# A change to a kernel

A Trainium2 kernel in raw Bass. Each change is traced through the code before it is run; then its result is given, and at the end why.

## The inputs

From the reference program:

~~~python
D_MODEL = 2048
BATCH = 1
SEQ = 128
DEPTH = 1
DEC_BATCH = 1
DEC_SEQ = 512
PAST_LEN = 256
GRID_W = 64
N_HEADS = 16
N_KV_HEADS = 4
HEAD_DIM = 128
Q_GROUP = N_HEADS // N_KV_HEADS
ATTN_WIDTH = N_HEADS * HEAD_DIM
KV_WIDTH = N_KV_HEADS * HEAD_DIM
WINDOW = 128
BLOCK = 128
CONV_WIDTH = D_MODEL // 2
CONV_KERNEL = 31
N_EXPERTS = 16
D_EXPERT = D_MODEL // 2
EC_FACTOR = 2
ROPE_BASE = 10000.0
EPS = 1e-6
N_MOD = 6
NEG = -1e30
SPLITS = (2 * CONV_WIDTH,
          2 * CONV_WIDTH + ATTN_WIDTH,
          2 * CONV_WIDTH + ATTN_WIDTH + KV_WIDTH,
          2 * CONV_WIDTH + ATTN_WIDTH + 2 * KV_WIDTH,
          2 * CONV_WIDTH + ATTN_WIDTH + 2 * KV_WIDTH + D_MODEL)
IN_COLS = 2 * CONV_WIDTH + ATTN_WIDTH + 2 * KV_WIDTH + 2 * D_MODEL
kernel_name = "hybrid_diffusion_conformer_swa_ec_step"
_drawn_inputs = setup_inputs
def setup_inputs(seed: int = 0) -> dict:
    key = jax.random.key(seed)
    ks = jax.random.split(key, 32)
    f32 = jnp.float32
    nrm = lambda k, shp, s: jax.random.normal(k, shp, f32) * s
    D = D_MODEL
    return {
        "x_prompt": nrm(ks[0], (BATCH, SEQ, D), 1.0),
        "x_sample": nrm(ks[1], (DEC_BATCH, DEC_SEQ, D), 1.0),
        "c": nrm(ks[2], (DEC_BATCH, D), 1.0),
        "cache_k": nrm(ks[3], (DEC_BATCH, DEPTH, PAST_LEN, N_KV_HEADS, HEAD_DIM), 1.0),
        "cache_v": nrm(ks[4], (DEC_BATCH, DEPTH, PAST_LEN, N_KV_HEADS, HEAD_DIM), 1.0),
        "c_ctx": nrm(ks[5], (D,), 1.0),
        "w_ada": nrm(ks[6], (DEPTH, D, N_MOD * D), 0.5 * D ** -0.5),
        "b_ada": nrm(ks[7], (DEPTH, N_MOD * D), 0.01),
        "norm1_g": 1.0 + nrm(ks[8], (DEPTH, D), 0.01),
        "w_in": nrm(ks[9], (DEPTH, D, IN_COLS), D ** -0.5),
        "conv_dw": nrm(ks[10], (DEPTH, CONV_KERNEL, CONV_WIDTH), CONV_KERNEL ** -0.5),
        "conv_dw_b": nrm(ks[11], (DEPTH, CONV_WIDTH), 0.01),
        "conv_ln_g": 1.0 + nrm(ks[12], (DEPTH, CONV_WIDTH), 0.01),
        "conv_ln_b": nrm(ks[13], (DEPTH, CONV_WIDTH), 0.01),
        "w_conv_out": nrm(ks[14], (DEPTH, CONV_WIDTH, D), CONV_WIDTH ** -0.5),
        "attn_sink": nrm(ks[15], (DEPTH, N_HEADS), 0.5),
        "w_attn_out": nrm(ks[16], (DEPTH, ATTN_WIDTH, D), ATTN_WIDTH ** -0.5),
        "w_out": nrm(ks[17], (DEPTH, D, D), D ** -0.5),
        "norm2_g": 1.0 + nrm(ks[18], (DEPTH, D), 0.01),
        "w_router": nrm(ks[19], (DEPTH, D, N_EXPERTS), D ** -0.5),
        "b_router": nrm(ks[20], (DEPTH, N_EXPERTS), 0.01),
        "w_exp_gate": nrm(ks[21], (DEPTH, N_EXPERTS, D, D_EXPERT), D ** -0.5),
        "w_exp_up": nrm(ks[22], (DEPTH, N_EXPERTS, D, D_EXPERT), D ** -0.5),
        "w_exp_down": nrm(ks[23], (DEPTH, N_EXPERTS, D_EXPERT, D), D_EXPERT ** -0.5),
        "final_norm_g": 1.0 + nrm(ks[24], (D,), 0.01),
    }
def setup_inputs(seed=0):
    import zlib
    import numpy as np
    out = dict(_drawn_inputs(seed))
    spreads = {}
    factors = {'cache_k': 6.151,
     'cache_v': 5.115,
     'b_ada': 4.327,
     'norm1_g': 5.971,
     'conv_dw_b': 8.0,
     'conv_ln_g': 8.0,
     'conv_ln_b': 8.0,
     'attn_sink': 8.0,
     'norm2_g': 8.0,
     'b_router': 8.0,
     'final_norm_g': 5.661}
    for name, (base, spread) in spreads.items():
        noise = np.random.default_rng([zlib.crc32(name.encode()), seed]).standard_normal(out[name].shape)
        drawn = base * np.exp(spread * noise) if base else spread * noise
        out[name] = __import__('jax').numpy.asarray(drawn.astype(out[name].dtype))
    for name, factor in factors.items():
        out[name] = (out[name] * factor).astype(out[name].dtype)
    return out
~~~

## The kernel

This version passes the check below. Parts that the changes do not touch are left out, as marked.

~~~python
import concourse.bass as bass
from concourse import mybir
from concourse.alu_op_type import AluOpType as ALU
F32 = mybir.dt.float32
F32R = mybir.dt.float32r
U32 = mybir.dt.uint32
ACT = mybir.ActivationFunctionType
AX = mybir.AxisListType.X
ds = bass.ds
D = 2048
KT = D // 128
NL = 512
NC = 128
N = NL + NC
# ... lines 15 to 18 left out
CT = CW // 128
TAPS = 31
PAD = TAPS // 2
NE = 16
FT = (D // 2) // 128
CAPL, CAPC = 2 * NL // NE, 2 * NC // NE
CAP = CAPL + CAPC
# ... lines 26 to 28 left out
HALF = N // 2
ZW = PAD + NL + 2 * PAD + NC + PAD
CO = ZW - 2 * PAD
UNIT = 2048
RAW, SPL = 4, 2
A1, QN, GN, SN, TN, CN, ON = 2 * KT, 24, 16, 32, 16, 8, 16
ADA = 6 * KT
U = 4
US = 8
G_Q = A1 - 2
LAG = 4
G_S = A1 + 2
KH = KT // 2
# ... lines 42 to 47 left out
G_T = G_S + 3 * SN
G_C = G_T + TN
G_O = G_C + CN
G_E = G_O + ON
CREDIT = SPL
CONDW = 62
SLOTS = CAP
PIECES = 2 * KT + 2 * FT
# ... lines 56 to 64 stand in the diff
    return j // 2 + (KT if j % 2 else 0)
def raw_use(first, stride, body, i, k):
    at = first + stride * k
    return at % RAW, at // RAW + i * (body * stride // RAW)
def build(nc, a, out):
    def sem(name):
        return nc.alloc_semaphore(name)
# ... lines 72 to 78 left out
    def at(name, shape, dtype, offset):
        offset = (offset + 31) // 32 * 32
        names[name] = nc.alloc_sbuf_tensor_at(name, shape, dtype, offset=offset)
        size = 4
        for x in shape[1:]:
            size *= x
        assert offset + size <= Z0, (name, offset + size)
        return names[name], offset + size
# ... lines 87 to 104 left out
    ident, o = at("ident", [128, 128], F32, o)
# ... lines 106 to 122 left out
    nrm, _ = at("nrm", [128, 4, 8], F32, o - 2 * N * 4)
# ... lines 124 to 126 left out
    att8, _ = at("att8", [128, 8, N], F32, o)
# ... lines 128 to 156 left out
    t3s, _ = at("t3s", [128, KH, HALF], F32, R0)
    t3lo, o = at("t3lo", [128, KH, HALF], F32R, R0)
    t1hi, o = at("t1hi", [128, KH, HALF], F32R, o)
    t1s, _ = at("t1s", [128, KH, HALF], F32, o)
    t1lo, o = at("t1lo", [128, KH, HALF], F32R, o)
    t2hi, o = at("t2hi", [128, KH, HALF], F32R, o)
    t2s, _ = at("t2s", [128, KH, HALF], F32, o)
# ... lines 164 to 166 left out
    hls, _ = at("hls", [128, KT, N], F32, X0 + KT * N * 4)
# ... lines 168 to 175 left out
    ls1, _ = at("ls1", [128, 672], F32, Y0 + CT * ZW * 4)
    ls2, _ = at("ls2", [128, 672], F32, Y0 + CT * ZW * 4 + 2688)
    ls3, _ = at("ls3", [128, 672], F32, Y0 + CT * ZW * 4 + 2 * 2688)
    lq, _ = at("lq", [128, 2, 672], F32, Y0 + CT * ZW * 4 + 3 * 2688)
    ON0 = Y0 + 2 * CT * N * 4 + (CT * ZW - CT * N) * 4
    gscrow, o = at("gscrow", [128, 2, D], F32, Y0)
# ... lines 182 to 184 left out
    xst, o = at("xst", [128, 2, 5, 128], F32, o)
    zst, o = at("zst", [128, 2, 5, 128], F32, o)
    cprod, _ = at("cprod", [128, 2, NE, KT], F32, o - N * 4)
    wrg, o = at("wrg", [128, 2, KT, NE], F32, o)
# ... lines 189 to 195 stand in the diff
    rstat, o = at("rstat", [128, 4, 5], F32, o)
    assert o <= SMALL - 512, (o, SMALL)
    stage, o = at("stage", [128, 3, 2, KT], F32, ON0 + 6 * N * 4)
    rowsb, o = at("rowsb", [96, 128], F32, o)
    assert o <= ON0 + 2 * D * 4
    lgt, o = at("lgt", [128, 256], F32, Y0)
    lg5, o = at("lg5", [128, 5, NE], F32, o)
    sm5b, o = at("sm5b", [128, 5], F32, o)
    rs16, o = at("rs16", [128, 5, 16], F32, o)
    work, o = at("work", [16, N], F32, o)
# ... lines 206 to 226 stand in the diff
    fst, o = at("fst", [128, 5, 8], F32, o)
    assert o <= R0 + 2 * UNIT * 4
    pu = nc.alloc_psum_tensor("pu", [128, 4, 512], F32)
    ps = nc.alloc_psum_tensor("ps", [128, 2, 512], F32)
    pt = nc.alloc_psum_tensor("pt", [128, 2, 512], F32)
    def dr(name, shape):
        return nc.dram_tensor(name, shape, F32).ap()
    qT_d, kT_d = dr("q_rot", [NH, 128, N]), dr("k_rot", [NKV, 128, N])
    v_d = dr("v_tok", [NKV, 128, 5, HD])
    at_d = dr("att", [NH, 128, N])
    zr_d = dr("glu_rows", [CT, 128, N])
    b12_d = nc.dram_tensor("kept_block", [2, 128, KH, HALF], F32R).ap()
# ... lines 239 to 245 stand in the diff
    hi_ready, lo_ready = sem("hi_ready"), sem("lo_ready")
    dense_mm = sem("dense_mm")
    psum_free = [sem("psum_free0"), sem("psum_free1")]
# ... lines 249 to 251 left out
    slot_loaded = [sem(f"slot_loaded{i}") for i in range(ERING)]
# ... lines 253 to 284 left out
    rows_stored, gscrow_loaded, slots_loaded = sem("rows_stored"), sem("gscrow_loaded"), sem("slots_loaded")
    rt_loaded, wrg_made, cst_sum, cst_mm = sem("rt_loaded"), sem("wrg_made"), sem("cst_sum"), sem("cst_mm")
    post_tr, post_mm, x_turned, z_turned = sem("post_tr"), sem("post_mm"), sem("x_turned"), sem("z_turned")
    acc_stored, z_stored = [sem("acc_stored0"), sem("acc_stored1")], [sem("z_stored0"), sem("z_stored1")]
# ... lines 289 to 297 stand in the diff
    st_mm, sp_hi, sp_lo = sem("st_mm"), sem("sp_hi"), sem("sp_lo")
    s_made, e1_made, combined = sem("s_made"), sem("e1_made"), sem("combined")
    t_made, t_hi, t_lo = sem("t_made"), sem("t_hi"), sem("t_lo")
    kept, zrow_stored, zt_loaded = sem("kept"), [sem("zrow_stored0"), sem("zrow_stored1")], sem("zt_loaded")
    blk_loaded, b12_loaded = slot_loaded[4:8], kept
# ... lines 303 to 307 left out
    def used_slot(n):
        return 16 if n < 4 else 16 * PAIRS if n < 8 else 0
# ... lines 310 to 314 left out
    ON_MM = CREDIT + QN + GN + SN + TN + 2 * CN
# ... lines 316 to 334 left out
    def keys_of(j):
        lo, hi = max(0, j - 1), min(NL // 128, j + 2)
        return lo, hi
    def sync_program(sp):
        def load(src, slot, use, first=False):
            if not first:
                sp.wait_ge(raw_freed[slot], 2 * use)
            sp.dma_start(raw[:, slot, :], src).then_inc(raw_loaded[slot], 16)
        sp.dma_start(cond[:, :, :], a["cond"]).then_inc(cond_loaded, 16)
        for c in range(4):
            sp.dma_start(xin[:, 4 * c:4 * c + 4, :], a["x"][:, 4 * c:4 * c + 4, :]).then_inc(slot_loaded[c], 16)
        for d in range(2):
            sp.dma_start(wfirst[:, d, :], a["w_in"][d]).then_inc(first_loaded[d], 16)
# ... lines 348 to 351 left out
        def load_block(u, b, at_):
            d, h = NKV + 2 * u + b // 2, b % 2
            sp.dma_start(blk[at_], a["w_in"][d][:, KH * 128 * h:KH * 128 * h + KH * 128]).then_inc(blk_loaded[at_], 16)
        sp.wait_ge(h_lo, KT)
        for u in range(PLAIN + 1):
            for n, b in enumerate((0, 2, 1, 3)):
                if u:
                    sp.wait_ge(sp_lo, 4 * (u - 1) + n + 1)
                load_block(u, b, b)
        for v in range(1, FAST):
            sp.wait_ge(sp_lo, product(v - 1, 3) + 1)
            load_block(PLAIN + v, 0, place(v, 0))
            sp.wait_ge(sp_lo, product(v - 1, 4) + 1)
            sp.wait_ge(s_made, 4 * v)
            load_block(PLAIN + v, 2, place(v, 2))
            sp.wait_ge(sp_lo, product(v - 1, 5) + 1)
            load_block(PLAIN + v, 3, 3)
            sp.wait_ge(sp_lo, product(v - 1, 6) + 1)
            load_block(PLAIN + v, 1, place(v, 1))
        sp.wait_ge(st_mm, product(FAST - 1, 2) + 1)
        for i in range(SN // US):
            for k in range(US):
                slot, use = raw_use(G_S, 3, US, i, k)
                load(a["w_in"][i * US + (QN + GN + k)], slot, use)
                for b in range(2):
                    at_ = G_S + 3 * k + 1 + b
                    if i == 0 and k == 0 and b == 1:
                        sp.wait_ge(st_mm, product(FAST - 1, 3) + 1)
                    load(a["w_ada"][i * (2 * US) + (A1 + 2 * k + b)], at_ % RAW, at_ // RAW + i * (3 * US // RAW))
        for name, first, n in (("w_attn_out", G_T, TN), ("w_conv_out", G_C, CN), ("w_out", G_O, ON)):
            with sp.Fori(0, n // U) as i:
                for k in range(U):
                    load(a[name][i * U + k], *raw_use(first, 1, U, i, k))
        def expert_unit(e, j):
            sp.dma_start(ering[:, (j + LEAD) % ERING, :],
                         a["w_experts"][e * EU + j]).then_inc(slot_loaded[(j + LEAD) % ERING], 16)
        for j in range(EU):
            if j < ERING - LEAD:
                sp.wait_ge(raw_freed[j], 2 * ((G_E + RAW - 1 - j) // RAW))
            if j == ERING - LEAD:
                sp.wait_ge(dense_mm, ON_MM + ON)
# ... lines 393 to 407 stand in the diff
        for q in range(5):
            for h in range(2):
                sp.wait_ge(fin_vec, MM_ALL + 2 * q + h + 1)
                sp.wait_ge(fin_act, MM_ALL + 2 * q + h + 1)
                sp.dma_start(out["y"][8 * h:8 * h + 8, :, 128 * q:128 * q + 128].rearrange("k p n -> p k n"),
                             fout[:, q, 8 * h:8 * h + 8, :]).then_inc(fin_stored, 16)
        sp.wait_ge(fin_stored, 16 * 10)
    def pool_program(pool):
        def settle():
            pool.sem_inc(passed, 1)
        pool.memset(ident[:, :], 0.0).then_inc(const_made, 1)
        pool.memset(ones[:, :], 1.0 / D).then_inc(const_made, 1)
# ... lines 420 to 423 left out
        for dst, name in ((bada, "b_ada"), (norms, "norms"), (taps, "taps"), (convp, "convp"),
                          (sinks, "sinks")):
            pool.dma_start(dst[:], a[name]).then_inc(small_loaded, 16)
# ... lines 427 to 434 left out
        def rotate(n, dst, state=None, stored=0):
# ... lines 436 to 444 left out
            pool.dma_start(dst, rbs[:, :]).then_inc(rope_stored, 16)
# ... lines 446 to 449 left out
        for n, src in enumerate((hhi, hlo)):
            pool.dma_start(b12_d[n], src[:, 0:KH, HALF:N]).then_inc(kept, 16)
# ... lines 452 to 539 left out
        pool.dma_start(rows_d[:, :], rowsb[:, :]).then_inc(rows_stored, 16)
        def load_x(t):
            pool.dma_start(xres[:, t % 3, :], a["x"][:, t, :]).then_inc(x_res[t % 3], 16)
        pool.wait_ge(dense_mm, ON_MM)
        for t in range(3):
            load_x(t)
        pool.dma_start(wr[:, :, :], a["w_router"]).then_inc(rt_loaded, 16)
        pool.wait_ge(rows_stored, 16)
        pool.dma_start(gscrow[:, :, :].rearrange("p s n -> p (s n)"),
# ... lines 549 to 558 stand in the diff
            if t + 3 < ON:
                pool.wait_ge(post_mm, t + 1)
# ... lines 561 to 581 stand in the diff
            if e + 1 < NE:
# ... lines 583 to 598 stand in the diff
    RV_RSTD = 7
# ... lines 600 to 606 stand in the diff
            if read is not None:
                pe.wait_ge(mod_ready, read)
            for kt in range(KT):
                g = 32 * (kt % 4)
                last = nc.tensor.matmul(bank[g:g + 32, 0:128], condw[:, kt, 30 - 2 * u:62 - 2 * u],
                                        raw[:, slot, kt * 128:kt * 128 + 128], start=u == 0 and kt < 4,
                                        stop=kt >= KT - 4, skip_group_check=True)
            last.then_inc(raw_freed[slot], 2)
# ... lines 615 to 618 left out
        def dense(d, p, dk, pk, hi, lo, k0, k1, off, kts):
            for kt in range(k0, k1):
                w = off + kt * 128
                for c in range(2):
                    o = pu[:, 2 * pk + c, 0:HALF]
                    cols = slice(c * HALF, c * HALF + HALF)
# ... lines 625 to 628 left out
            if k1 == kts:
                last.then_inc(dense_mm, 1)
# ... lines 631 to 634 left out
        def mean_over_channels(src, dst, width, signal):
# ... lines 636 to 638 left out
            last.then_inc(signal, 1)
        pe.sem_inc(dense_mm, CREDIT)
        pe.sem_inc(att_qk, 10)
        pe.sem_inc(att_pv, 1)
        pe.sem_inc(att_tr, 1)
# ... lines 644 to 690 left out
        def half_product(g, out, form, first):
            right, rest = half(form, True), half(form, False)
            for k in range(KH):
                w = slice(128 * k, 128 * k + 128)
                nc.tensor.matmul(out, bhi[:, g % 3, w], right[:, k, :], start=first and k == 0, stop=False,
                                 skip_group_check=True)
                nc.tensor.matmul(out, bhi[:, g % 3, w], rest[:, k, :], start=False, stop=False, skip_group_check=True)
                last = nc.tensor.matmul(out, blo[:, g % 2, w], right[:, k, :], start=False, stop=k == KH - 1,
                                        skip_group_check=True)
# ... lines 700 to 777 left out
        def pv(i, n):
            h, j = STEPS[n]
            lo, hi = keys_of(j)
# ... lines 781 to 788 left out
        def opening(c, k0, k1):
            for at_ in range(k0, k1):
# ... lines 791 to 793 left out
                w, cols, o = slice(128 * kt, 128 * kt + 128), slice(c * HALF, c * HALF + HALF), pu[:, c, 0:HALF]
# ... lines 795 to 799 left out
        for i in range(SN // US):
            for k in range(US):
# ... lines 802 to 804 left out
                parts = max(2, len(steps))
# ... lines 806 to 816 left out
                for x in range(parts):
# ... lines 818 to 827 left out
                    if x < 2:
                        at_ = G_S + 3 * k + 1 + x
# ... lines 830 to 872 left out
        def post(t):
# ... lines 874 to 886 left out
            for q in range(5):
                g, c = 32 * (q % 4), 128 * (q // 4)
                last = nc.tensor.matmul(pt[g:g + NE, 1, c:c + 128], wrg[:, q // 4, t, :],
                                        xres[:, t % 3, 128 * q:128 * q + 128], start=t == 0 and q < 4, stop=t == ON - 1,
                                        skip_group_check=True)
# ... lines 892 to 899 left out
        pe.wait_ge(res_sum, ON)
# ... lines 901 to 905 left out
        nc.tensor.matmul(pu[:, 0, 0:128], lgt[:, 0:128], ident[:, :], start=True, stop=True, skip_group_check=True)
        last = nc.tensor.matmul(pu[:, 0, 128:160], lgt[:, 128:256], ident[:, 0:32], start=False, stop=True,
                                skip_group_check=True)
        last.then_inc(rt_pe, 1)
        pe.wait_ge(x_turned, ON)
        pe.wait_ge(z_turned, ON)
        pe.wait_ge(rt_vec, RV_AFF)
        for q in range(5):
# ... lines 914 to 924 stand in the diff
                                           ident[0:SLOTS, 0:SLOTS])
# ... lines 926 to 956 stand in the diff
                if j == 16:
                    hid_turn(2 * e + 2, TURNS * e + 5, 1)
                if following and 18 <= j < 22:
                    slots_turn(j - 18, 4 * e + (j - 18 + 5), TURNS * e + (j - 12), j % 2)
# ... lines 961 to 974 left out
    def scalar_program(act):
        def split_hi(slot, use, d, dk):
            act.wait_ge(raw_loaded[slot], 16 * (use + 1))
            act.wait_ge(dense_mm, d_done(d))
            nc.scalar.copy(whi[:, dk, :], raw[:, slot, :]).then_inc(hi_ready, 1)
            act.wait_ge(hi_ready, d + 1)
            act.sem_inc(raw_freed[slot], 1)
        def ada_read_out(slot, use, bank, row):
            act.wait_ge(raw_freed[slot], 2 * use + 2)
            nc.scalar.copy(row, bank[:, 0:128]).then_inc(ada_read, 1)
        for freed in (att_exp, att_pt, att_out):
            act.sem_inc(freed, 1)
        act.wait_ge(const_made, 4)
        act.wait_ge(cond_loaded, 16)
        nc.scalar.activation(condw[:, :, 30:32], cond[:, :, :], ACT.Silu).then_inc(cond_ready, 1)
        for kt in range(KT):
            act.wait_ge(slot_loaded[kt // 4], 16)
# ... lines 992 to 994 left out
        def first_hi(d):
            act.wait_ge(first_loaded[d], 16)
            nc.scalar.copy(whi[:, d, :], wfirst[:, d, :]).then_inc(hi_ready, 1)
# ... lines 998 to 1041 left out
        def sum_hi(v, n):
            g, src = product(v, n), stmp[:, :] if n == 2 else blk[home(v, n)]
# ... lines 1044 to 1129 left out
        def softmax(i, n):
            h, j = STEPS[n]
            lo, hi = keys_of(j)
# ... lines 1133 to 1145 left out
        def turned(i, n):
            h, j = STEPS[n]
            lo, hi = keys_of(j)
# ... lines 1149 to 1160 left out
        def stage_s(i):
            def next_unit(k):
                slot, use, d2 = ahead(i, k, US, G_S, 3, QN + GN, SN, G_T)
                split_hi(slot, use, d2, k % 2)
            for k in range(US):
# ... lines 1166 to 1169 left out
                parts = max(2, len(steps))
                for x in range(parts):
# ... lines 1172 to 1174 left out
                    if k == US - 1 and x == 1:
                        at_ = G_S + 3 * k + 1 + x
# ... lines 1177 to 1211 left out
        def ln_swish():
            act.wait_ge(ln_c, LN_RSTD)
            for m in range(CT):
# ... lines 1215 to 1217 left out
                row = lt2 if m % 2 else lt1
# ... lines 1219 to 1225 left out
                nc.scalar.copy(ahi[:, m, :], row[:, 0:N]).then_inc(ln_hi, 1)
# ... lines 1227 to 1231 left out
        for t in range(TN):
            act.wait_ge(dense_mm, D_T + t + 1 + CREDIT)
# ... lines 1234 to 1240 left out
        for m in range(KT):
            act.wait_ge(mix_sum, m + 1)
            nc.scalar.copy(hhi[:, m, :], (lt2 if m % 2 else lt1)[:, 0:N]).then_inc(mix_hi, 1)
# ... lines 1244 to 1247 left out
        def tokens_out(t):
            act.wait_ge(post_tr, t + 1)
            if t >= 2:
                act.wait_ge(acc_stored[t % 2], 16 * (t // 2))
            nc.scalar.copy(xst[:, t % 2, :, :], flat).then_inc(x_turned, 1)
        for t in range(ON):
# ... lines 1254 to 1259 left out
            finish_split(t, D_T + TN + CN, G_O, None, ON)
        tokens_out(ON - 1)
        act.wait_ge(post_mm, ON)
        act.wait_ge(wrg_made, 2)
        for g, w in ((0, 256), (64, 128)):
            last = nc.scalar.copy(lgt[g:g + NE, 0:w], pt[g:g + NE, 1, 0:w])
        last.then_inc(lgt_made, 1)
        act.wait_ge(rt_vec, 2)
# ... lines 1268 to 1302 stand in the diff
            nc.scalar.activation(fst[:, 2, q0:q1], fst[:, 4, q0:q1], ACT.Sqrt).then_inc(fin_root, 1)
        with act.Fori(0, NE - 1) as e:
            expert(e, True)
        expert(NE - 1, False)
        nc.scalar.activation(fst[:, 4, 7:8], ones[:, 0:1], ACT.Sqrt)
        for h in range(2):
            for q in range(5):
                act.wait_ge(slot_loaded[5 * h + q], 32 * NE + 16 + used_slot(5 * h + q))
# ... lines 1311 to 1337 left out
    def vector_program(vec):
# ... lines 1339 to 1343 left out
        def split_lo(slot, use, d, dk):
            vec.wait_ge(hi_ready, d + 1)
            nc.vector.tensor_tensor(wlo[:, dk, :], raw[:, slot, :], whi[:, dk, :].bitcast(F32),
                                    ALU.subtract).then_inc(lo_ready, 1)
# ... lines 1348 to 1370 left out
        c2 = "p (c n) -> p c n"
# ... lines 1372 to 1414 left out
        def form_sum(form, k, terms):
            dst, n = made(form, k), len(terms)
            in0 = terms[0]
            for x, (op, in1) in enumerate(terms[1:]):
                ins = nc.vector.tensor_tensor(dst, in0, in1, op)
# ... lines 1420 to 1712 left out
        for r, src in enumerate((mod[:, 3 * KT:4 * KT, :], gsc[:, :, :], mod[:, 5 * KT:6 * KT, :])):
# ... lines 1714 to 1760 left out
        def ln_low():
            for m in range(CT):
                vec.wait_ge(ln_hi, m + 1)
                row = lt2 if m % 2 else lt1
# ... lines 1765 to 1787 left out
        for m in range(KT):
# ... lines 1789 to 1793 left out
            row = (lt2 if m % 2 else lt1)[:, 0:N]
# ... lines 1795 to 1810 left out
        def tokens_z(t):
# ... lines 1812 to 1816 left out
            cols = slice(128 * t, 128 * t + 128)
# ... lines 1818 to 1861 left out
        vec.wait_ge(post_mm, ON)
# ... lines 1863 to 1867 left out
        rv = [0]
        def rt(ins):
            rv[0] += 1
            ins.then_inc(rt_vec, 1)
            vec.wait_ge(rt_vec, rv[0])
# ... lines 1873 to 1884 left out
        vec.wait_ge(rt_pe, 1)
# ... lines 1886 to 1896 left out
        vec.wait_ge(rt_pe, 2)
        for src, w0, w1, s0, cap in ((ps[0:16, 0, :], 0, NL, 0, CAPL), (ps[0:16, 1, 0:NC], NL, N, CAPL, CAPC)):
            for r in range(cap // 8):
                s8 = slice(s0 + 8 * r, s0 + 8 * r + 8)
                rt(nc.vector.max(vals[:, s8], src))
                rt(nc.vector.max_index(idxu[:, s8], vals[:, s8], src))
                if r + 1 < cap // 8:
                    rt(nc.vector.match_replace(work[:, w0:w1], vals[:, s8], src, -1.0))
                src = work[:, w0:w1]
        rt(nc.vector.tensor_copy(idxf[:, 0:CAPL], idxu[:, 0:CAPL]))
# ... lines 1907 to 1926 stand in the diff
            nc.vector.scalar_tensor_tensor(out=xe[:, cols], in0=xe[:, cols], scalar=xe[:, D:D + 1], in1=shslot[:, cols],
# ... lines 1928 to 1968 stand in the diff
        fc = [0]
        def fc_link(ins):
            fc[0] += 1
# ... lines 1972 to 2000 left out
    with nc.Block() as block:
        @block.sync
        def _(sp):
            sync_program(sp)
        @block.gpsimd
        def _(pool):
            pool_program(pool)
        @block.tensor
        def _(pe):
            tensor_program(pe)
        @block.scalar
        def _(act):
            scalar_program(act)
        @block.vector
        def _(vec):
            vector_program(vec)
def laid_out(x):
# ... lines 2018 to 2027 left out
    tok = np.concatenate([w["x_sample"][0], w["x_prompt"][0]], axis=0)
# ... lines 2029 to 2047 left out
    o["cache_v"] = f(w["cache_v"][0, 0].reshape(2, 128, NKV, HD).transpose(2, 1, 0, 3))
# ... lines 2049 to 2051 left out
    o["w_router"] = f(w["w_router"][0].reshape(KT, 128, NE).transpose(1, 0, 2))
    o["b_router"] = f(w["b_router"][0].reshape(NE, 1))
    def columns(w, m):
        k, n = w.shape
# ... lines 2056 to 2063 stand in the diff
    o["w_experts"] = f(np.concatenate(ew))
    own = np.zeros((128, 2), np.float32)
    own[:CAP, 0] = 1
    own[128 - CAP:, 1] = 1
    o["own"] = own
    quarter = HD // 4
    inv = 10000.0 ** (-np.arange(quarter, dtype=np.float32) / np.float32(quarter))
    t = np.arange(NL)
# ... lines 2072 to 2105 left out
~~~

## The check

Each version is built for the chip and then run in the instruction-level simulator with its race detector on. The run must end, and the outputs must be finite and agree with the reference within bounds. A version can fail by a data race, a semaphore race, a deadlock, NaN or inf, wrong values, a read of memory that it has not written, or a refusal by the build. The simulator fills memory that was never written with NaN and refuses most reads of bytes that still belong to an earlier tile.

## Change 1, to the kernel above

~~~diff
--- before.py
+++ after.py
@@ -56,9 +56,9 @@
 EU = PIECES // 2
 ERING = 12
 LEAD = ERING - 2
-AHEAD = 3
 ROW = D + 16
 TURNS = 6
+WIDE = CAPL + 32
 def ada_use(j):
     return raw_use(j, 0, 1, 0, 0)
 def ada_of(j):
@@ -189,7 +189,8 @@
     wr, o = at("wr", [128, KT, NE], F32, o)
     assert o <= ON0, (o, ON0)
     shslot, o = at("shslot", [SLOTS, D], F32, ON0)
-    g2slot, o = at("g2slot", [SLOTS, D], F32, o)
+    g2l, o = at("g2l", [128, 2, 512], F32, o)
+    g2c, o = at("g2c", [128, 2, 256], F32, o)
     cst, o = at("cst", [128, 5, NE], F32, o)
     brow, o = at("brow", [128, NE], F32, o)
     csum, o = at("csum", [128, 2, NE], F32, o)
@@ -206,21 +207,22 @@
     vals, o = at("vals", [16, SLOTS], F32, o)
     idxu, o = at("idxu", [16, SLOTS], U32, o)
     idxf, o = at("idxf", [16, SLOTS], F32, o)
-    gate_all, o = at("gate_all", [SLOTS, NE], F32, o)
+    gate2, o = at("gate2", [128, 2, NE], F32, o)
+    idx2, o = at("idx2", [128, 2, NE], U32, o)
+    vdup, o = at("vdup", [16, 2, 128], F32, o)
+    idup, o = at("idup", [16, 2, 128], F32, o)
     idx_all, o = at("idx_all", [SLOTS, NE], U32, o)
     xe, o = at("xe", [SLOTS, ROW], F32, o)
-    ysl, o = at("ysl", [SLOTS, D], F32, o)
-    hid, o = at("hid", [SLOTS, 512], F32, o)
-    xhi, o = at("xhi", [128, KT, SLOTS], F32R, o)
-    xlo, o = at("xlo", [128, KT, SLOTS], F32R, o)
-    fsq, _ = at("fsq", [128, 2, 1024], F32, o - 2 * KT * SLOTS * 4)
-    hthi, o = at("hthi", [128, FT, SLOTS], F32R, o)
-    htlo, o = at("htlo", [128, FT, SLOTS], F32R, o)
+    yl, o = at("yl", [128, 2, 512], F32, o)
+    yc, o = at("yc", [128, 2, 256], F32, o)
+    hidl, o = at("hidl", [128, 256], F32, o)
+    hidc, o = at("hidc", [128, 128], F32, o)
+    fsq, o = at("fsq", [128, 2, 1024], F32, o)
+    xt, o = at("xt", [128, KT, WIDE], F32, o)
+    ht, o = at("ht", [128, 2, 384], F32, o)
     assert o <= ON0, (o, ON0)
     ering, o = at("ering", [128, ERING, UNIT], F32, X0)
     assert o == R0 + 2 * UNIT * 4
-    ehi, o = at("ehi", [128, AHEAD, UNIT], F32R, o)
-    elo, o = at("elo", [128, AHEAD, UNIT], F32R, o)
     assert o <= Y0, (o, Y0)
     fin, o = at("fin", [128, 5, D], F32, X0)
     fout, o = at("fout", [128, 5, KT, 128], F32, o)
@@ -239,7 +241,8 @@
     th_d = dr("gates_tanh", [2 * KT, 128, N])
     mx_d = dr("mixed_a", [KT, 128, N])
     rows_d = dr("mod_rows", [96, 128])
-    acc_d = dr("tokens_acc", [N, D])
+    acc_d = dr("tokens_acc", [N + 16, D])
+    acc_l, acc_c = (acc_d.rearrange("n (t x) -> (n t) x", t=t) for t in (4, 8))
     z_d = dr("tokens_z", [N, ROW])
     raw_loaded = [sem(f"raw_loaded{i}") for i in range(RAW)]
     raw_freed = [sem(f"raw_freed{i}") for i in range(RAW)]
@@ -289,9 +292,9 @@
     sq_mm, rstd_stored = sem("sq_mm"), sem("rstd_stored")
     lgt_made = sem("lgt_made")
     rt_pe, rt_vec, rt_act = sem("rt_pe"), sem("rt_vec"), sem("rt_act")
-    ex_hi, ex_lo, ex_mm = sem("ex_hi"), sem("ex_lo"), sem("ex_mm")
+    ex_mm = sem("ex_mm")
     xe_loaded, xe_made = sem("xe_loaded"), sem("xe_made")
-    psu_mm, psu_hi, psu_lo = sem("psu_mm"), sem("psu_hi"), sem("psu_lo")
+    psu_mm, psu_copied = sem("psu_mm"), sem("psu_copied")
     hid_silu, hid_done = sem("hid_silu"), sem("hid_done")
     y_made, y_free, y_added = sem("y_made"), sem("y_free"), sem("y_added")
     y_last = [sem("y_last0"), sem("y_last1")]
@@ -393,15 +396,15 @@
             if j == ERING:
                 sp.wait_ge(xe_loaded, 16)
             if j >= ERING:
-                sp.wait_ge(ex_lo, j - ERING + 1)
+                sp.wait_ge(ex_mm, j - ERING + 1)
             expert_unit(0, j)
         with sp.Fori(1, NE) as e:
             for j in range(EU):
-                sp.wait_ge(ex_lo, e * EU + (j - ERING + 1))
+                sp.wait_ge(ex_mm, e * EU + (j - ERING + 1))
                 expert_unit(e, j)
-        sp.wait_ge(ex_lo, NE * EU - 5)
+        sp.wait_ge(ex_mm, NE * EU - 5)
         for h in range(2):
-            sp.wait_ge(y_last[h], 16)
+            sp.wait_ge(y_last[h], 32)
             cols = slice(1024 * h, 1024 * h + 1024)
             for q in range(5):
                 sp.dma_start(fin[:, q, cols], acc_d[128 * q:128 * q + 128, cols]).then_inc(slot_loaded[5 * h + q], 16)
@@ -549,10 +552,14 @@
                        rows_d[32:64, :].rearrange("a c -> (a c)").partition_broadcast(128)).then_inc(gscrow_loaded, 16)
         pool.wait_ge(mix_lo, KT)
         pool.dma_start(brow[:, :], a["b_router"].rearrange("e o -> (e o)").partition_broadcast(128)).then_inc(rt_loaded, 16)
-        for dst, first in ((shslot, 0), (g2slot, 64)):
-            for s, p0, p1 in ((0, 0, CAPL), (1, CAPL, SLOTS)):
-                row = rows_d[first + 16 * s:first + 16 * s + 16, :].rearrange("a c -> (a c)")
-                pool.dma_start(dst[p0:p1, :], row.partition_broadcast(p1 - p0)).then_inc(slots_loaded, 16)
+        for s, p0, p1 in ((0, 0, CAPL), (1, CAPL, SLOTS)):
+            row = rows_d[16 * s:16 * s + 16, :].rearrange("a c -> (a c)")
+            pool.dma_start(shslot[p0:p1, :], row.partition_broadcast(p1 - p0)).then_inc(slots_loaded, 16)
+        for s, dst, n, wide in ((0, g2l, 2, 64), (1, g2c, 4, 32)):
+            for t in range(n):
+                for h in range(2):
+                    row = rows_d[64 + 16 * s:80 + 16 * s, :].rearrange("a c -> (a c)")[1024 * (n * h + t) // n:1024 * (n * h + t + 1) // n]
+                    pool.dma_start(dst[wide * t:wide * t + wide, h, :], row.partition_broadcast(wide)).then_inc(slots_loaded, 16)
         tok = "(t p) c -> p t c"
         for t in range(ON):
             cols = slice(128 * t, 128 * t + 128)
@@ -561,21 +568,24 @@
                 pool.wait_ge(res_sq, t + 1)
                 load_x(t + 3)
             pool.wait_ge(x_turned, t + 1)
-            pool.dma_start(acc_d[:, cols].rearrange(tok, p=128), xst[:, t % 2, :, :]).then_inc(acc_stored[t % 2], 16)
+            pool.dma_start(acc_d[0:N, cols].rearrange(tok, p=128), xst[:, t % 2, :, :]).then_inc(acc_stored[t % 2], 16)
             pool.wait_ge(z_turned, t + 1)
             pool.dma_start(z_d[:, cols].rearrange(tok, p=128), zst[:, t % 2, :, :]).then_inc(z_stored[t % 2], 16)
+        pool.wait_ge(slots_loaded, 16 * 14)
+        pool.dma_start(acc_d[N:N + 16, :], shslot[0:16, :]).then_inc(rstd_stored, 16)
         pool.wait_ge(rt_vec, RV_RSTD)
         pool.dma_start(z_d[:, D:ROW].rearrange(tok, p=128), rs16[:, :, :]).then_inc(rstd_stored, 16)
         def gather(e):
             pool.indirect_dma_start(xe[:, :], None, z_d[:, :],
                                     bass.IndirectOffsetOnAxis(ap=idx_all[:, e:e + 1], axis=0)).then_inc(xe_loaded, 16)
-        def scatter(e):
-            pool.indirect_dma_start(acc_d[:, :], bass.IndirectOffsetOnAxis(ap=idx_all[:, e:e + 1], axis=0), ysl[:, :],
-                                    None, compute_op=ALU.add).then_inc(y_added, 16)
+        def scatter(e, h, signal):
+            for dst, c, src in ((acc_l, 0, yl), (acc_c, 1, yc)):
+                pool.indirect_dma_start(dst[:, :], bass.IndirectOffsetOnAxis(ap=idx2[:, c, e:e + 1], axis=0), src[:, h, :],
+                                        None, element_offset=1024 * h, compute_op=ALU.add).then_inc(signal, 16)
         for b in range(2):
             pool.wait_ge(z_stored[b], 16 * (ON // 2))
             pool.wait_ge(acc_stored[b], 16 * (ON // 2))
-        pool.wait_ge(rstd_stored, 16)
+        pool.wait_ge(rstd_stored, 32)
         pool.wait_ge(rt_vec, RV_END)
         gather(0)
         for e in range(NE):
@@ -583,16 +593,15 @@
                 pool.wait_ge(psu_mm, 4 + TURNS * e)
                 gather(e + 1)
             if e:
-                pool.wait_ge(y_added, 16 * e)
+                pool.wait_ge(y_added, 64 * e)
             pool.sem_inc(y_free, 1)
             if e + 1 < NE:
-                pool.wait_ge(y_made, 2 * e + 4)
-                scatter(e)
+                for h in range(2):
+                    pool.wait_ge(y_made, 2 * e + 3 + h)
+                    scatter(e, h, y_added)
         for h in range(2):
             pool.wait_ge(y_made, 2 * NE + 1 + h)
-            pool.indirect_dma_start(acc_d[:, :], bass.IndirectOffsetOnAxis(ap=idx_all[:, NE - 1:NE], axis=0),
-                                    ysl[:, 1024 * h:1024 * h + 1024], None, element_offset=1024 * h,
-                                    compute_op=ALU.add).then_inc(y_last[h], 16)
+            scatter(NE - 1, h, y_last[h])
         pool.wait_ge(vx_stored, 16 * NKV)
         pool.wait_ge(rope_stored, 16 * (2 * NKV + NH))
     FIN = ((0, 1), (1, 5))
@@ -600,7 +609,8 @@
     RV_LOGITS = 11
     RV_AFF = 14
     RV_TOP = RV_AFF + 3 * (CAPL // 8) - 1 + 3 * (CAPC // 8) - 1 + 2
-    RV_END = RV_TOP + 2
+    RV_END = RV_TOP + 1
+    RV_DUP = RV_END + 13
     def tensor_program(pe):
         def ada_unit(slot, use, u, bank, read=None):
             pe.wait_ge(raw_loaded[slot], 16 * (use + 1))
@@ -914,11 +924,16 @@
             last = nc.tensor.transpose(ps[0:16, q // 4, 128 * (q % 4):128 * (q % 4) + 128], lg5[:, q, :], ident[:, :])
         last.then_inc(rt_pe, 1)
         pe.wait_ge(rt_vec, RV_TOP)
-        nc.tensor.transpose(pt[0:SLOTS, 0, 0:NE], vals[:, :], ident[0:16, 0:16])
         nc.tensor.transpose(pt[0:SLOTS, 0, NE:2 * NE], idxf[:, :], ident[0:16, 0:16]).then_inc(rt_pe, 1)
+        pe.wait_ge(rt_vec, RV_DUP)
+        for n, src in enumerate((vdup, idup)):
+            for c in range(2):
+                at_ = 64 + NE * (2 * n + c)
+                last = nc.tensor.transpose(pt[:, 0, at_:at_ + NE], src[:, c, :], ident[0:16, 0:16])
+        last.then_inc(rt_pe, 1)
         def slots_turn(g, made, turn, bank):
             pe.wait_ge(xe_made, made)
-            pe.wait_ge(psu_lo, turn + 1)
+            pe.wait_ge(psu_copied, turn + 1)
             for k in range(4):
                 c = 128 * (4 * g + k)
                 last = nc.tensor.transpose(ps[:, bank, SLOTS * k:SLOTS * k + SLOTS], xe[:, c:c + 128],
@@ -926,31 +941,38 @@
             last.then_inc(psu_mm, 1)
         def hid_turn(made, turn, bank):
             pe.wait_ge(hid_done, made)
-            pe.wait_ge(psu_lo, turn + 1)
-            for k in range(4):
-                last = nc.tensor.transpose(ps[:, bank, SLOTS * k:SLOTS * k + SLOTS], hid[:, 128 * k:128 * k + 128],
-                                           ident[0:SLOTS, 0:SLOTS])
+            pe.wait_ge(psu_copied, turn + 1)
+            for k in range(2):
+                nc.tensor.transpose(ps[:, bank, 128 * k:128 * k + 128], hidl[:, 128 * k:128 * k + 128], ident[:, :])
+            last = nc.tensor.transpose(ps[:, bank, 256:384], hidc[:, :], ident[:, :])
             last.then_inc(psu_mm, 1)
         def expert(e, following):
             for j in range(EU):
                 if j in (0, 8):
                     pe.wait_ge(y_made, 2 * e + (j // 8 + 1))
                 if j in (0, 2, 4, 6):
-                    pe.wait_ge(psu_lo, TURNS * e + (3 + j // 2))
+                    pe.wait_ge(psu_copied, TURNS * e + (3 + j // 2))
                 if j in (16, 18):
-                    pe.wait_ge(psu_lo, TURNS * e + (7 + (j - 16) // 2))
-                pe.wait_ge(ex_lo, e * EU + (j + 1))
+                    pe.wait_ge(psu_copied, TURNS * e + (7 + (j - 16) // 2))
+                slot = (j + LEAD) % ERING
+                pe.wait_ge(slot_loaded[slot], 32 * e + (16 * (j // ERING + 1) + used_slot(slot)))
                 h = j // 8 if j < 16 else 2 + (j - 16) // 4
                 kts = KT if h < 2 else FT
-                for b in range(2):
-                    k = 2 * (j % 8 if h < 2 else j % 4) + b
-                    hi, lo = (xhi[:, k, :], xlo[:, k, :]) if h < 2 else (hthi[:, k, :], htlo[:, k, :])
-                    for left, ring in ((hi, ehi), (hi, elo), (lo, ehi)):
-                        for c in range(2):
-                            w = 1024 * b + 512 * c
-                            last = nc.tensor.matmul(pu[0:SLOTS, 2 * (h % 2) + c, :], left, ring[:, j % AHEAD, w:w + 512],
-                                                    start=k == 0 and left is hi and ring is ehi,
-                                                    stop=k == kts - 1 and left is lo)
+                for c, parts, wide in ((0, 2, 512), (1, 4, 256)):
+                    for b in range(2):
+                        k = 2 * (j % 8 if h < 2 else j % 4) + b
+                        q = k % 4
+                        if h < 2:
+                            left = xt[:, k, CAPL:WIDE] if c else xt[:, k, 0:CAPL]
+                        elif c:
+                            left = ht[:, k // 4, 256 + 32 * q:288 + 32 * q]
+                        else:
+                            left = ht[:, k // 4, 128 * (q % 2) + 64 * (q // 2):128 * (q % 2) + 64 * (q // 2) + 64]
+                        for t in range(parts):
+                            g, w = 128 // parts, 1024 * b + wide * t
+                            last = nc.tensor.matmul(pu[g * t:g * t + g, 2 * c + h % 2, 0:wide], left,
+                                                    ering[:, slot, w:w + wide], start=k == 0, stop=k == kts - 1,
+                                                    skip_group_check=True)
                 last.then_inc(ex_mm, 1)
                 if j == 9:
                     hid_turn(2 * e + 1, TURNS * e + 4, 0)
@@ -1268,35 +1290,27 @@
         nc.scalar.activation(rstat[:, 0, :], rstat[:, 1, :], ACT.Sqrt).then_inc(rt_act, 1)
         act.wait_ge(rt_vec, RV_LOGITS)
         nc.scalar.activation(lg5[:, :, :], lg5[:, :, :], ACT.Exp).then_inc(rt_act, 1)
-        def unit_hi(e, j):
-            slot = (j + LEAD) % ERING
-            act.wait_ge(slot_loaded[slot], 32 * e + (16 * (j // ERING + 1) + used_slot(slot)))
-            nc.scalar.copy(ehi[:, j % AHEAD, :], ering[:, slot, :]).then_inc(ex_hi, 1)
-        def turned_hi(dst, turn, bank):
+        def slots_copy(g, turn, bank):
             act.wait_ge(psu_mm, turn + 1)
-            nc.scalar.copy(dst, ps[:, bank, 0:4 * SLOTS].rearrange("p (k s) -> p k s", k=4)).then_inc(psu_hi, 1)
+            nc.scalar.copy(xt[:, 4 * g:4 * g + 4, 0:SLOTS],
+                           ps[:, bank, 0:4 * SLOTS].rearrange("p (k s) -> p k s", k=4)).then_inc(psu_copied, 1)
+        def hid_copy(h, turn, bank):
+            act.wait_ge(psu_mm, turn + 1)
+            nc.scalar.copy(ht[:, h, :], ps[:, bank, 0:384]).then_inc(psu_copied, 1)
         def silu(e, h):
             act.wait_ge(ex_mm, e * EU + 8 * (h + 1))
-            nc.scalar.activation(hid[:, :], pu[0:SLOTS, 2 * h, :], ACT.Silu).then_inc(hid_silu, 1)
-        act.wait_ge(dense_mm, ON_MM + ON)
-        for j in range(AHEAD):
-            unit_hi(0, j)
+            nc.scalar.activation(hidl[:, :].rearrange("p (q f) -> p q f", q=2),
+                                 pu[:, h, :].rearrange("p (q s f) -> p q s f", q=2, s=2)[:, :, 0, :], ACT.Silu)
+            nc.scalar.activation(hidc[:, :], pu[:, 2 + h, 0:128], ACT.Silu).then_inc(hid_silu, 1)
         for g in range(4):
-            turned_hi(xhi[:, 4 * g:4 * g + 4, :], g, g % 2)
+            slots_copy(g, g, g % 2)
         def expert(e, following):
-            for j in range(EU):
-                if j in (7, 15):
-                    silu(e, j // 8)
-                if j == 16:
-                    turned_hi(hthi[:, 4:8, :], TURNS * e + 5, 1)
-                if following or j + AHEAD < EU:
-                    act.wait_ge(ex_mm, e * EU + (j + 1))
-                    unit_hi(e, j + AHEAD)
-                if j == 10:
-                    turned_hi(hthi[:, 0:4, :], TURNS * e + 4, 0)
-                if following and 18 <= j < 22:
-                    g = j - 18
-                    turned_hi(xhi[:, 4 * g:4 * g + 4, :], TURNS * e + (6 + g), g % 2)
+            for h in range(2):
+                silu(e, h)
+                hid_copy(h, TURNS * e + 4 + h, h)
+            if following:
+                for g in range(4):
+                    slots_copy(g, TURNS * e + 6 + g, g % 2)
         def tile_root(g):
             act.wait_ge(fin_c, 5 * FAST + 7 * g + 3)
             q0, q1 = FIN[g]
@@ -1907,20 +1921,9 @@
         rt(nc.vector.tensor_scalar(idxf[:, CAPL:SLOTS], idxu[:, CAPL:SLOTS], float(NL), None, ALU.add))
         assert rv[0] == RV_TOP, (rv, RV_TOP)
         vec.wait_ge(rt_pe, 3)
-        rt(nc.vector.tensor_copy(gate_all[:, :], pt[0:SLOTS, 0, 0:NE]))
         rt(nc.vector.tensor_copy(idx_all[:, :], pt[0:SLOTS, 0, NE:2 * NE]))
         assert rv[0] == RV_END, (rv, RV_END)
-        vec.sem_inc(psu_lo, 2)
         vec.sem_inc(y_made, 2)
-        def unit_lo(e, j):
-            vec.wait_ge(ex_hi, e * EU + (j + 1))
-            slot = (j + LEAD) % ERING
-            nc.vector.tensor_tensor(elo[:, j % AHEAD, :], ering[:, slot, :], ehi[:, j % AHEAD, :].bitcast(F32),
-                                    ALU.subtract).then_inc(ex_lo, 1)
-        def turned_lo(dst, hi, turn, bank):
-            vec.wait_ge(psu_hi, turn + 1)
-            nc.vector.tensor_tensor(dst, ps[:, bank, 0:4 * SLOTS].rearrange("p (k s) -> p k s", k=4), hi.bitcast(F32),
-                                    ALU.subtract).then_inc(psu_lo, 1)
         def modulate(e, g):
             vec.wait_ge(xe_loaded, 16 * (e + 1) if isinstance(e, int) else e * 16 + 16)
             cols = slice(512 * g, 512 * g + 512)
@@ -1928,41 +1931,55 @@
                                            op0=ALU.mult, op1=ALU.add).then_inc(xe_made, 1)
         def gated(e, h):
             vec.wait_ge(hid_silu, 2 * e + (h + 1))
-            gate = gate_all[:, e:e + 1] if isinstance(e, int) else gate_all[:, ds(e, 1)]
-            nc.vector.scalar_tensor_tensor(out=hid[:, :], in0=pu[0:SLOTS, 2 * h + 1, :], scalar=gate, in1=hid[:, :],
-                                           op0=ALU.mult, op1=ALU.mult).then_inc(hid_done, 1)
+            last = None
+            for c, dst, up in ((0, hidl[:, :].rearrange("p (q f) -> p q f", q=2),
+                                pu[:, h, :].rearrange("p (q s f) -> p q s f", q=2, s=2)[:, :, 1, :]),
+                               (1, hidc[:, :], pu[:, 2 + h, 128:256])):
+                gate = gate2[:, c, e:e + 1] if isinstance(e, int) else gate2[:, c, ds(e, 1)]
+                last = nc.vector.scalar_tensor_tensor(out=dst, in0=up, scalar=gate, in1=dst, op0=ALU.mult, op1=ALU.mult)
+            last.then_inc(hid_done, 1)
         def slots_y(e, h):
             vec.wait_ge(ex_mm, e * EU + (20 + 4 * h))
             if h == 0:
                 vec.wait_ge(y_free, e + 1)
-            cols = slice(1024 * h, 1024 * h + 1024)
-            nc.vector.tensor_tensor(ysl[:, cols].rearrange(c2, c=2), pu[0:SLOTS, 2 * h:2 * h + 2, :],
-                                    g2slot[:, cols].rearrange(c2, c=2), ALU.mult).then_inc(y_made, 1)
-        vec.wait_ge(slots_loaded, 64)
-        for j in range(2):
-            unit_lo(0, j)
+            nc.vector.tensor_tensor(yl[:, h, :], pu[:, h, :], g2l[:, h, :], ALU.mult)
+            nc.vector.tensor_tensor(yc[:, h, :], pu[:, 2 + h, 0:256], g2c[:, h, :], ALU.mult).then_inc(y_made, 1)
+        vec.wait_ge(slots_loaded, 16 * 14)
+        for b in range(2):
+            vec.wait_ge(acc_stored[b], 16 * (ON // 2))
+            vec.wait_ge(z_stored[b], 16 * (ON // 2))
+        nc.vector.memset(xt[:, :, SLOTS:WIDE], 0.0).then_inc(psu_copied, 2)
+        rt(nc.vector.memset(vdup[:, 1, :], 0.0))
+        pads = idup[:, 1, :].rearrange("p (q s) -> p q s", q=4)
+        for s in range(15):
+            nc.vector.memset(pads[:, :, CAPC + s:CAPC + s + 1], 8.0 * N + 8 * (s // 4) + s % 4)
+        rt(nc.vector.memset(pads[:, :, 31:32], 8.0 * N + 27))
+        for q in range(1, 4):
+            pad = idup[:, 1, 32 * q + CAPC:32 * q + 32]
+            rt(nc.vector.tensor_scalar(pad, pad, 1.0, 32.0 * q, ALU.mult, ALU.add))
+        rt(nc.vector.tensor_copy(vdup[:, 0, :].rearrange("p (t s) -> p t s", t=2),
+                                 vals[:, 0:CAPL].unsqueeze(1).to_broadcast([16, 2, CAPL])))
+        rt(nc.vector.tensor_copy(vdup[:, 1, :].rearrange("p (q s) -> p q s", q=4)[:, :, 0:CAPC],
+                                 vals[:, CAPL:SLOTS].unsqueeze(1).to_broadcast([16, 4, CAPC])))
+        for t in range(2):
+            rt(nc.vector.tensor_scalar(idup[:, 0, 64 * t:64 * t + 64], idxf[:, 0:CAPL], 4.0, float(t), ALU.mult, ALU.add))
+        for q in range(4):
+            rt(nc.vector.tensor_scalar(idup[:, 1, 32 * q:32 * q + CAPC], idxf[:, CAPL:SLOTS], 8.0, float(q), ALU.mult,
+                                       ALU.add))
+        assert rv[0] == RV_DUP, (rv, RV_DUP)
+        vec.wait_ge(rt_pe, 4)
+        rt(nc.vector.tensor_copy(gate2[:, :, :], pt[:, 0, 64:64 + 2 * NE].rearrange("p (c e) -> p c e", c=2)))
+        rt(nc.vector.tensor_copy(idx2[:, :, :], pt[:, 0, 64 + 2 * NE:64 + 4 * NE].rearrange("p (c e) -> p c e", c=2)))
         for g in range(4):
             modulate(0, g)
-        for g in range(4):
-            turned_lo(xlo[:, 4 * g:4 * g + 4, :], xhi[:, 4 * g:4 * g + 4, :], g, g % 2)
-        unit_lo(0, 2)
         def expert(e, following):
-            for j in range(EU):
-                if j in (7, 15):
-                    gated(e, j // 8)
-                if j == 16:
-                    turned_lo(htlo[:, 4:8, :], hthi[:, 4:8, :], TURNS * e + 5, 1)
-                if following or j + AHEAD < EU:
-                    unit_lo(e, j + AHEAD)
-                if j == 10:
-                    turned_lo(htlo[:, 0:4, :], hthi[:, 0:4, :], TURNS * e + 4, 0)
-                if following and 11 <= j < 15:
-                    modulate(e + 1, j - 11)
-                if following and 18 <= j < 22:
-                    g = j - 18
-                    turned_lo(xlo[:, 4 * g:4 * g + 4, :], xhi[:, 4 * g:4 * g + 4, :], TURNS * e + (6 + g), g % 2)
-                if j in (19, 23):
-                    slots_y(e, (j - 19) // 4)
+            gated(e, 0)
+            if following:
+                for g in range(4):
+                    modulate(e + 1, g)
+            gated(e, 1)
+            for h in range(2):
+                slots_y(e, h)
         with vec.Fori(0, NE - 1) as e:
             expert(e, True)
         expert(NE - 1, False)
@@ -2056,8 +2073,8 @@
         return w.reshape(k // 128, 128, n // m, m).transpose(2, 0, 1, 3)
     ew = []
     for e in range(NE):
-        g, u = columns(w["w_exp_gate"][0, e], 512), columns(w["w_exp_up"][0, e], 512)
-        both = np.concatenate([g, u], axis=3).reshape(2 * KT, 128, 1024)
+        g, u = columns(w["w_exp_gate"][0, e], 128), columns(w["w_exp_up"][0, e], 128)
+        both = np.concatenate([g, u], axis=3).reshape(2, 4, KT, 128, 256).transpose(0, 2, 3, 1, 4).reshape(2 * KT, 128, 1024)
         down = columns(w["w_exp_down"][0, e], 1024).reshape(2 * FT, 128, 1024)
         v = np.concatenate([both, down])
         ew.append(v.reshape(PIECES // 2, 2, 128, 1024).transpose(0, 2, 1, 3).reshape(PIECES // 2, 128, UNIT))
~~~

### Trace

1. The diff, in order.
 - Constants: AHEAD goes, WIDE = 64 + 32 = 96.
 - SBUF: g2slot becomes g2l and g2c. gate2, idx2, vdup, idup, yl, yc, hidl, hidc, xt and ht replace gate_all, ysl, hid and the hi/lo pairs. ehi and elo go.
 - DRAM: acc_d gains 16 rows and the views acc_l and acc_c.
 - Semaphores: ex_hi and ex_lo go and ex_mm stays; psu_hi and psu_lo become psu_copied.
 - SP: ring refills follow ex_mm, and y_last waits for 32.
 - Pool: 14 slot loads, one pad-row store, four scatters per expert.
 - PE: new index transposes, fp32 matmuls in column tiles.
 - ACT and Vector: shorter expert bodies. The host reorders gate and up.

2. Does it fit? From Y0, in bytes: lgt 1024, lg5 320, sm5b 32, rs16 320, work 2560, vals/idxu/idxf 960, gate2/idx2 256, vdup/idup 2048, idx_all 64, xe 8256 make 15840. yl/yc add 6144, hidl/hidc 1536, fsq 8192, xt 6144, ht 3072, giving 40928. ON0 - Y0 = 2·8·640·4 + 8·60·4 = 42880, so it fits. After ON0: shslot 8192, g2l 4096, g2c 2048, then cst starts at +14336 and rstat ends at +14928.

3. cst, brow and csum now lie below `ON0 + 6 * N * 4` (+15360). Could older rows still be live? brow follows `pool.wait_ge(mix_lo, KT)`, the wait that already guarded shslot and g2slot over these bytes. stage and rowsb begin at +15360, clear of rstat. The writes of cst and csum are left out, so no fault can be read from them.

4. xt overlays the xst/zst neighbourhood. Its pad memset comes after Vector waits for acc_stored and z_stored at 16*8 on both parities, so all 32 stores have landed. ACT's first xt write follows psu_mm, which follows xe_made from Vector after those waits. ht is written after PE has left wrg. fsq no longer shares bytes with an operand.

5. Index arithmetic. rt calls after RV_END: 1 + 1 + 3 + 2 + 2 + 4 = 13, matching RV_DUP. RV_END = RV_TOP + 1 matches one remaining copy. rt_pe reaches 3 at the idxf transpose and 4 at the last of four. The fifteen unsignalled memsets are followed by a signalled one on the same strict-FIFO engine before pads are read. vdup's zeroing is waited for before its data lands, and both halves of vdup and idup are full before RV_DUP.

6. Are scatter rows right and unique? acc_l has 512-wide rows: index 4n+t plus element offset 1024h is row 4n+2h+t, column 512(2h+t), which is what partition 64t+slot of yl holds. acc_c: 8n+q, plus 4h, column 256(4h+q). Pads are 5120 + 8(s//4) + s%4 + 32q. For q=3, s=15 that is 5243, and with h=1 it is 5247, the last of 656·8 = 5248 rows. All 64 pads differ, which matters because the Trainium skill's DMA page says a repeated destination in one scatter loses an addend. Pad rows are initialised from shslot, and rstd_stored at 32 covers both of its DMAs.

7. Are pad values finite? xt[:, :, 80:96] is zero, so gate and up are 0, silu(0)=0, vdup is 0, and all of g2c is loaded. slots_loaded: 2 + 4 + 8 = 14 DMAs, 224 in both waits.

8. Weight order. Each gate/up piece has four blocks [gate 128 | up 128]. c=0 places blocks 2t, 2t+1 at partitions 64t; c=1 places block t at 32t. silu takes s=0, gated s=1. After transposition block q is at 128(q%2)+64(q//2), or at 256+32q for c=1, exactly the `left` slices. Block 4h+q is down row tile k.

9. PSUM. h=0 and h=2 use banks 0 and 2; h=1 and h=3 use 1 and 3. Does j=16 overwrite what gated(e,0) reads? hid_turn at j=9 waited for hid_done 2e+1. j=20 is behind hid_turn at j=16, waiting for 2e+2. j=0 and j=8 wait for y_made 2e+1 and 2e+2, the previous two slots_y calls. Each `start` clears only its own quadrants, as the Trainium skill's PSUM page gives for the zero region, so the column tiles keep their sums.

10. psu_copied starts at 2 by the memset, and turn n makes it n+3. Turn n waits for n+1, the copy of turn n-2 on the same bank. j=0 of e waits for 6e+3, the first slots copy; j=16 for 6e+7; j=18 for 6e+8; middle e=7: 45, 49, 50. ACT cannot increment before the memset, since PE's first turn needs it. xt for e+1 is overwritten only after transposes at j=18 on, behind all j<16 matmuls, which the Trainium skill says complete in order.

11. Ring. Unit j waits for ex_mm ≥ e·24+j-11, so unit j-12 of the same slot is finished. PE waits 32e+16 or 32e+32 plus used_slot. At the end 384-5 = 379 leaves j=19..23, slots 5 to 9, while fin is slots 0 to 4. ACT's fst write follows turn 5 of the last expert, past j=13.

12. Deadlock? For e=0: Pool gathers 1 after psu_mm 4 and raises y_free; Vector does gated 0, modulates 1, gated 1, slots_y; Pool scatters at y_made 3 and 4. Next y_free needs y_added 64, which is 4·16. At e=14 the same holds; e=15 uses y_last, 2·16 = 32 each. No cycle appears.

13. Up to four scatters are now in flight together through views that each span acc_d. Do they touch the same bytes? Latent indices stay below token 512 and the others at 512 or above; the halves differ in columns. yl[:, h] and yc[:, h] are rewritten only after y_free. By actual addresses nothing overlaps; how the detector forms an indirect footprint is not printed. The earlier code already had two column halves of one row in flight at once.

14. The layout, counts and waits agree. The riskiest new access is the paired accumulate into acc_l and acc_c, closed by disjoint tokens and `pool.wait_ge(y_added, 64 * e)`. The forecast is a pass, with the detector's view of those overlapping views as the remaining doubt.

Verdict before the run: it passes the check (chance of passing: 77 in 100).

### Result

The version passed the check.

## Why change 1 passed

A near version failed with a data race:

~~~text
RaceCondition: Single-core race (core 0)
WRITE(fsq_167) without proper synchronization with prior op READ(ht_169) which is PE instruction #17800, but this WRITE is only synchronized with PE instructions through #17798.
Prior Instruction I-17080 :  PE Matmult out=[dt.float32@pu_set+131584:[[2048, 64], [1, 512]]] in=[dt.float32@ering_170_set+12800:[[24576, 128], [1, 512]], dt.float32@ht_169_set:[[768, 128], [1, 64]]] start_tensor_calc=True stop_tensor_calc=False tile_size=(128, 64) tile_position=(0, 64) 
[cut]
~~~

From that version to this one:

~~~diff
--- before.py
+++ after.py
@@ -218,5 +218,5 @@
     hidl, o = at("hidl", [128, 256], F32, o)
     hidc, o = at("hidc", [128, 128], F32, o)
-    fsq, _ = at("fsq", [128, 2, 1024], F32, o)
+    fsq, o = at("fsq", [128, 2, 1024], F32, o)
     xt, o = at("xt", [128, KT, WIDE], F32, o)
     ht, o = at("ht", [128, 2, 384], F32, o)
~~~

The tight place is the SBUF map. `fsq, o = at("fsq", [128, 2, 1024], F32, o)` advances `o` by 8192 bytes, so `xt` and `ht` start beyond the scratch. The near version wrote `fsq, _`. There, fsq's 8192 bytes covered all 6144 of xt and the first 2048 of ht's 3072.

Its message names that pair: WRITE(fsq_167) against a PE read of ht_169. The output at +131584 is partition 64, bank 1. The ring offset 12800 is slot 6 plus 512, and ht starts at column 0 with start_tensor_calc=True. That is unit j=20, k=0, t=1, in h=3.

The final stage starts on the first half too early for that read. `slots_y(e, 0)` waits for ex_mm at e·24+20, so units 0 to 19 only. SP's `NE * EU - 5` = 379 covers the last expert through j=18. Nothing seen in the half-0 chain waits for j=20; the fsq writer itself is in left-out lines, so the chain is likely.

The kernel before the change kept its `fsq` inside the 10240 bytes of xhi and xlo, which of the matmul units only those below j=16 read; hthi came after them. The rule, from the code and the message: scratch may share bytes with an operand that is read before it only if its writer is ordered, here by a wait, behind that operand's last read.

The trace in hindsight. The forecast was right. Step 2 decided it by counting fsq's 8192 bytes separately from xt and ht, and step 4 drew the point: "fsq no longer shares bytes with an operand". Neither asked why sharing would now fail; no step followed the half-0 chain against the j=20 to 23 reads of ht. Step 3 left the writes of cst and csum open, and step 4's "xst/zst neighbourhood" rests on left-out sizes. The pass shows that the checker accepts the paired scatters through acc_l and acc_c, the doubt of step 13, and reports no fault in the left-out accesses; it says nothing about the chip.

To carry over. When operands are resized beside a scratch buffer placed with `_`, list which operand bytes the scratch covers and check that its writer waits for their last read, including the second half when the final stage starts after the first.
